# A change to a kernel

A Trainium2 kernel in raw Bass. Each change is traced through the code before it is run; then its result is given, and at the end why.

## The inputs

From the reference program:

~~~python
D_MODEL = 2048
BATCH = 1
SEQ = 512
DEPTH = 1
GRID_W = 64
NA_HEADS = 16
NA_HEAD_DIM = 64
NA_WIDTH = NA_HEADS * NA_HEAD_DIM
NA_WIN_ROWS = 8
NA_WIN_COLS = 16
NA_QBLOCK_COLS = 16
NA_KBLOCK_COLS = NA_QBLOCK_COLS + NA_WIN_COLS
ML_HEADS = 4
ML_HEAD_DIM = 256
ML_WIDTH = ML_HEADS * ML_HEAD_DIM
ML_CHUNK = 128
CONV_WIDTH = 3
D_FF = 5504
LN_EPS = 1e-5
NEG_BIG = -1e30
DEEPNORM_ALPHA = (2 * DEPTH) ** 0.25
DEEPNORM_BETA = (8 * DEPTH) ** -0.25
IN_SIZES = (3 * NA_WIDTH, ML_WIDTH, ML_WIDTH, ML_WIDTH, ML_WIDTH, 4 * ML_HEADS, 2 * D_MODEL)
IN_WIDTH = sum(IN_SIZES)
IN_SPLIT_POINTS = tuple(int(v) for v in np.cumsum(IN_SIZES)[:-1])
kernel_name = "hybrid_natten_mlstm_convglu_deepnorm"
_drawn_inputs = setup_inputs
def setup_inputs(seed: int = 0) -> dict:
    key = jax.random.key(seed)
    ks = jax.random.split(key, 20)
    f32 = jnp.float32
    nrm = lambda k, shape, sc: jax.random.normal(k, shape, f32) * sc
    L = DEPTH
    return {
        "x": nrm(ks[0], (BATCH, SEQ, D_MODEL), 1.0),
        "w_in": nrm(ks[1], (L, D_MODEL, IN_WIDTH), D_MODEL ** -0.5),
        "na_rpb": nrm(ks[2], (L, NA_HEADS, 2 * NA_WIN_ROWS - 1, 2 * NA_WIN_COLS - 1), 0.1),
        "ml_conv_w": nrm(ks[3], (L, CONV_WIDTH, 2 * ML_WIDTH), CONV_WIDTH ** -0.5),
        "ml_conv_b": nrm(ks[4], (L, 2 * ML_WIDTH), 0.02),
        "ml_igate_b": nrm(ks[5], (L, 2 * ML_HEADS), 0.1),
        "ml_fgate_b": jnp.linspace(3.0, 6.0, 2 * ML_HEADS, dtype=f32)[None, :] + nrm(ks[6], (L, 2 * ML_HEADS), 0.1),
        "ml_norm_w": 1.0 + nrm(ks[7], (L, ML_WIDTH), 0.1),
        "w_branch_na": nrm(ks[8], (L, NA_WIDTH, D_MODEL), NA_WIDTH ** -0.5),
        "w_branch_ml": nrm(ks[9], (L, ML_WIDTH, D_MODEL), ML_WIDTH ** -0.5),
        "w_out": nrm(ks[10], (L, D_MODEL, D_MODEL), D_MODEL ** -0.5 * DEEPNORM_BETA),
        "ln1_g": 1.0 + nrm(ks[11], (L, D_MODEL), 0.1),
        "ln1_b": nrm(ks[12], (L, D_MODEL), 0.02),
        "ffn_w_up": nrm(ks[13], (L, D_MODEL, 2 * D_FF), D_MODEL ** -0.5),
        "ffn_conv_w": nrm(ks[14], (L, CONV_WIDTH, D_FF), CONV_WIDTH ** -0.5),
        "ffn_conv_b": nrm(ks[15], (L, D_FF), 0.02),
        "ffn_w_down": nrm(ks[16], (L, D_FF, D_MODEL), D_FF ** -0.5 * DEEPNORM_BETA),
        "ln2_g": 1.0 + nrm(ks[17], (L, D_MODEL), 0.1),
        "ln2_b": nrm(ks[18], (L, D_MODEL), 0.02),
    }
def setup_inputs(seed=0):
    import zlib
    import numpy as np
    out = dict(_drawn_inputs(seed))
    spreads = {}
    factors = {'na_rpb': 8.0,
     'ml_conv_b': 8.0,
     'ml_igate_b': 46.005,
     'ml_norm_w': 3.755,
     'ln1_b': 2.775,
     'ffn_conv_b': 8.0,
     'ln2_b': 2.856}
    for name, (base, spread) in spreads.items():
        noise = np.random.default_rng([zlib.crc32(name.encode()), seed]).standard_normal(out[name].shape)
        drawn = base * np.exp(spread * noise) if base else spread * noise
        out[name] = __import__('jax').numpy.asarray(drawn.astype(out[name].dtype))
    for name, factor in factors.items():
        out[name] = (out[name] * factor).astype(out[name].dtype)
    return out
~~~

## The kernel

This version passes the check below. Parts that the changes do not touch are left out, as marked.

~~~python
import math
import numpy as np
import concourse.bass as bass
from concourse import mybir
from contextlib import ExitStack
F32 = mybir.dt.float32
F32R = mybir.dt.float32r
ACT = mybir.ActivationFunctionType
ALU = mybir.AluOpType
AX = mybir.AxisListType
P = 128
S = 512
D = 2048
KB = D // P
TT = S // P
GRID_W = 64
ROWS = S // GRID_W
# ... lines 18 to 20 left out
STRIP = 8
NJ = GRID_W // QCOLS
KSTART = [min(max(QCOLS * j - WIN_COLS // 2, 0), GRID_W - KCOLS) for j in range(NJ)]
NA_W = 1024
NA_H = 16
ML_W = 1024
ML_H = 4
DFF = 5504
# ... lines 29 to 32 left out
RPB_R, RPB_C = 15, 31
RPB_HEAD = RPB_R * RPB_C
TABLE = 7 * RPB_C + KCOLS + WIN_COLS
PAD = 16
# ... lines 37 to 42 left out
C_MLQ, C_MLK, C_MLV, C_MLO = (3 * NA_W + n * ML_W for n in range(4))
# ... lines 44 to 53 stand in the diff
OPS = (2, 3, 4, 0, 5, 6, 1)
# ... lines 55 to 58 left out
W_STEPS = 2 * W_GROUPS
W_PIECES = ((0, 2), (2, 2))
# ... lines 61 to 66 left out
N_W = 14 * W_STEPS
N_UP = N_W + 7 * FB
# ... lines 69 to 71 left out
N_LEFT = 6
BIAS_DMAS = 2
N_STEPS = 2 * NGROUP
PIECES = ((0, 2), (2, 2), (4, 1))
# ... lines 76 to 78 left out
def regions(held, spare, steps):
    out = []
    for step in range(steps):
        out.append(held)
        q11, q12, q22, q21 = held
        held, spare = (spare, q11, q21, q22), q12
    return out
REGIONS = regions((2, 3, 0, 1), 4, N_STEPS)
W_REGIONS = regions((0, 1, 2, 3), 4, W_STEPS)
# ... lines 88 to 93 left out
PAR_MLW, PAR_MLB, PAR_NW, PAR_G1, PAR_B1 = 0, 48, 64, 72, 88
PAR_FW, PAR_FB = 128, 128 + 3 * FB
PAR_OFF = (0, PAR_FW, PAR_FW + 2 * FB)
FWD_AT = (0, 4, 7, 9)
BWD_AT = (0, 1, 3, 6)
def do(hooks, u):
    for step in hooks.get(u, ()):
# ... lines 101 to 107 left out
def build(nc, x, w_in, na_rpb, ml_conv_w, ml_conv_b, ml_igate_b, ml_fgate_b, ml_norm_w, w_bna, w_bml,
          w_out, ln1_g, ln1_b, w_up, ffn_conv_w, ffn_conv_b, w_down, ln2_g, ln2_b, consts, out):
    ctx = ExitStack()
    with ctx:
        K = 1024
        ARENA = 16640
        def sb(name, shape, offset, dt=F32):
            return nc.alloc_sbuf_tensor_at(name, shape, dt, offset=ARENA + int(offset))
# ... lines 116 to 121 left out
        x_free = sb("x_free", [P, 2, KB, S], 32 * K)
        xt_hi, xt_lo, x_f32 = x_hl[:, 0, :, :], x_hl[:, 1, :, :], x_hl[:, :, :, :].bitcast(F32)
# ... lines 124 to 151 left out
        kt_lo = sb("kt_lo", [P, 2, S], 164 * K, F32R)
# ... lines 153 to 159 stand in the diff
        cv = sb("cv", [P, 2, S], 193 * K)
# ... lines 161 to 173 left out
        gw_tiles = [sb(f"gw{n}", [P, 2, 8, P], at * K, F32R) for n, at in enumerate((16, 24, 160))]
# ... lines 175 to 185 left out
        uw = sb("uw", [P, 3, 2, 8, P], 0, F32R)
        aop = sb("aop", [P, 7, 8, 2, 256], 32 * K, F32R)
        hs = [sb(f"hs{n}", [P, 8, 256], at * K) for n, at in enumerate((24, 160, 8))]
        quad = [[sb(f"quad{n}{q}", [P, 8, P], (at + 4 * q) * K) for q in range(4)] for n, at in enumerate((144, 168))]
# ... lines 190 to 214 left out
        par = sb("par", [P, 3 * P], 202 * K + 512)
# ... lines 216 to 226 left out
        rpb_pad = nc.dram_tensor("rpb_pad", [PAD + NA_H * RPB_HEAD + PAD], F32)
        rdram = nc.dram_tensor("rdram", [ML_H, 2 * S], F32)
# ... lines 229 to 237 stand in the diff
            if o >= 3:
                return x_sum[:, o - 3, k, :, :]
            kb, t = ((k + 8, 0), (k + 8, 1), (k, 0))[o]
            return x_hl[:, :, kb, t * 256:(t + 1) * 256]
        def y_part(j):
            return y_raw[j // 2][:, 2 * (j % 2):2 * (j % 2) + 2, :]
# ... lines 244 to 273 left out
            return step, rest // 2, rest % 2
# ... lines 275 to 283 stand in the diff
                return left_b[:, cols].rearrange("p (b c) -> p b c", b=2), 6
# ... lines 285 to 289 left out
        def uses(step, r):
            return sum(r in held for held in REGIONS[:step + 1])
# ... lines 292 to 304 left out
        ps = ctx.enter_context(nc.psum_tensor("ps", [P, 8, 512], F32))
        x_in = [sem(f"x_in{n}") for n in range(len(X_PIECES))]
        weights_in = [sem(f"weights_in{i}") for i in range(RAW)]
        quad_in = [[sem(f"quad_in{n}{q}") for q in range(4)] for n in range(2)]
        w_quad_in = [sem(f"w_quad_in{n}") for n in range(5)]
        t1_in = [sem(f"t1_in{n}") for n in range(2)]
# ... lines 311 to 313 left out
        w_hi_ready, w_lo_ready, unit_used = sem("w_hi_ready"), sem("w_lo_ready"), sem("unit_used")
# ... lines 315 to 326 left out
        g_out = (s["ident_in"], x_in[0])
        g_in, y_in = (s["wg_in"], s["mask_in"]), (s["const_in"], s["rscr_out"], s["pad_out"], s["gb_in"])
        Y_FROM = (16, 16, 48, 64)
        LATER = {"y_stored": ("par_in", 176), "xs_formed": ("xt_ps", 16), "xs_hi_done": ("xt_hi_done", 16), "xs_lo_done": ("xt_lo_done", 16),
# ... lines 331 to 337 stand in the diff
            free_v bank_read na_qk_done yna_h""".split()
# ... lines 339 to 348 left out
        win = w_in[0]
        @block.sync
        def _(sp):
            def unit(src, shape, u, n, **dims):
# ... lines 353 to 356 left out
                    dst = dst.rearrange(shape, **dims)
# ... lines 358 to 369 stand in the diff
                ml_units(h)
            with sp.Fori(0, 4) as i:
                for k in range(8):
                    unit(wk[:, 4 * (k % 4):4 * (k % 4) + 4, bass.ds(i * 256 + (2 * NA_W + P * (k // 4)), P)], "p (k c) -> p k c",
                         U_NA + i * 24, k, k=4)
# ... lines 375 to 380 left out
            def gate_quadrants(step):
                for q, last_use in ((0, 4), (3, 5), (1, 6), (2, 6)):
# ... lines 383 to 390 left out
                            sp.wait_ge(s["smx_done"], 16)
# ... lines 392 to 423 stand in the diff
                for n, (row, col) in enumerate(((0, 0), (0, 1), (1, 1), (1, 0))):
                    if step == 0:
                        sp.wait_ge(s["g_used"], FROM["g_used"] + N_G)
# ... lines 427 to 446 left out
            def quadrants(step):
# ... lines 448 to 452 left out
                for q, last_use in ((0, 4), (3, 5), (1, 6), (2, 6)):
                    if step >= 2:
                        sp.wait_ge(s["op_lo"], N_W + 7 * (step - 2) + last_use + 1)
                    first = step * P + DFF * (q % 2)
# ... lines 457 to 496 left out
        def _(pool):
# ... lines 498 to 563 left out
            for i in range(1, 4):
# ... lines 565 to 567 left out
# ... lines 568 to 574 stand in the diff
                    for b in range(2):
                        pool.dma_start(x_free[:, 1, 0:4, 256 + b * P:256 + (b + 1) * P], src[b],
                                       accum_op=ALU.add).then_inc((gt1_in[1], s["r_in"])[b], 16)
                    return
                pool.dma_start(gq[step % 2][1][:, :, :], win.rearrange("(k p) c -> p k c", p=P)[:, 0:8, first:first + P],
# ... lines 580 to 586 left out
# ... lines 587 to 598 stand in the diff
                    pool.wait_ge(s["g_lo"], FROM["g_lo"] + N_G)
# ... lines 600 to 603 left out
                pool.dma_start(mg[m % 2][:, :, :], g_dram[m].rearrange("p (g s) -> p g s", g=2)).then_inc(g_in[m % 2], 16)
# ... lines 605 to 610 left out
# ... lines 611 to 617 stand in the diff
# ... lines 618 to 638 left out
            for i, o in enumerate(OPS):
                pool.wait_ge(s["op_used"], w_piece(1, i, 1) + 1)
                w_op(1, o)
# ... lines 642 to 647 stand in the diff
# ... lines 648 to 653 left out
            def add_b11(step):
                pool.wait_ge(quad_in[step % 2][1], quad_count(step))
# ... lines 656 to 719 left out
        def _(act):
# ... lines 721 to 738 left out
            def gate_copy():
                act.wait_ge(s["gate_rows"], 1)
                nc.scalar.activation(gate_parts[:, :], ps[:, 4, :], ACT.Copy).then_inc(s["wg_hi_done"], 1)
# ... lines 742 to 746 left out
            def exp_minus_m():
# ... lines 748 to 755 stand in the diff
                        c = u // 8 - 1
                        for b in range(2):
                            act.wait_ge(s["qk_done"], h * 4 + (2 * c + b + 2))
                            nc.scalar.activation((qt_hi, kt_hi)[c][:, b, :], (qt, kt)[c][:, b, :], ACT.Copy).then_inc(s["qk_hi_done"], 1)
                    if u % 8 == 7:
                        c = u // 8
                        act.wait_ge(unit_used, ub + (8 * (c + 1) + HL))
                        if c < 2:
                            for b in range(2):
# ... lines 765 to 782 stand in the diff
                    act.wait_ge(s["vtr_done"], h + 2)
                    act.wait_ge(s["pv_done"], h * 4 + 1)
                    nc.scalar.activation(vtok_hi[:, :, 0:256], ps[:, 4:6, :].rearrange("p b (t c) -> p (b t) c", t=2),
                                         ACT.Copy).then_inc(s["vtok_done"], 1)
                def decay(c):
                    if c == 0:
                        act.wait_ge(s["rmask_done"], h + 1)
# ... lines 790 to 797 left out
                def weights_hi(c):
# ... lines 799 to 801 left out
                    nc.scalar.activation(wmat_hi[:, 1, bo:bo + (c + 1) * P], wmat[:, 1, bo:bo + (c + 1) * P],
                                         ACT.Copy).then_inc(s["sw_hi_done"], 1)
                def std():
                    act.wait_ge(s["var_done"], h + 1)
                    nc.scalar.activation(rstd[:, :], veps[:, :], ACT.Sqrt).then_inc(s["std_done"], 1)
                return {1: [v_token_major, lambda: decay(0)], 2: [lambda: decay(1)], 3: [lambda: decay(2), lambda: weights_hi(0)],
# ... lines 808 to 814 stand in the diff
                for u in range(8):
                    hi(ub, u8, u + HL)
                    for b, after in enumerate((first_out, 7)):
# ... lines 818 to 824 left out
            def na_qk(i, pr, hooks):
                ub, u8 = i * 24 + U_NA, i * 3 + U_NA // 8
# ... lines 827 to 866 left out
            def gate_hi(n):
# ... lines 868 to 876 left out
                else:
                    act.wait_ge(s["g_formed"], FROM["g_formed"] + 3 * step + {2: 1, 4: 2, 6: 3}[i])
                if n < 2:
                    act.wait_ge(unit_used, U_MG - 2 + HL)
                elif n == 2:
                    act.wait_ge(s["g_used"], FROM["g_used"] + 1)
                elif n == 3:
                    act.wait_ge(s["s_done"], 16)
                else:
                    act.wait_ge(s["g_used"], FROM["g_used"] + n - 2)
                nc.scalar.activation(gate_part(n, 0), src, ACT.Copy).then_inc(s["g_hi"], 1)
# ... lines 888 to 914 left out
            def gate_u3(step):
                act.wait_ge(s["g_used"], FROM["g_used"] + 7 * step + 5)
                if step >= 2:
                    act.wait_ge(g_out[step % 2], 16 * (step // 2 + 1))
                nc.scalar.activation(gate_tile(step), bank_halves(gate_bank(step, 1)), ACT.Copy).then_inc(s["g_u3"], 1)
            def gate_lows(step):
                act.wait_ge(s["g_used"], FROM["g_used"] + 7 * step + 7)
                act.wait_ge(s["g_c22"], FROM["g_c22"] + step + 1)
                nc.scalar.activation(gate_tile(step), gate_pair(step, slice(256, 512)), ACT.Copy).then_inc(s["g_low"], 1)
            def na_sigmoid(step):
                act.wait_ge(s["g_na_sum"], FROM["g_na_sum"] + step + 1)
                nc.scalar.activation(gate_tile(step), gate_tile(step), ACT.Sigmoid).then_inc(s["g_na_sg"], 1)
            def ml_sigmoid(step):
                act.wait_ge(s["g_ml_sum"], FROM["g_ml_sum"] + step + 1)
# ... lines 929 to 940 stand in the diff
# ... lines 941 to 947 left out
                    if i == 2 and step:
                        gate_lows(step - 1)
                    if n >= 2:
                        gate_hi(n)
                    if i == 3 and step:
                        na_sigmoid(step - 1)
# ... lines 954 to 968 stand in the diff
# ... lines 969 to 973 left out
                nc.scalar.activation(dst[:, :, 0, :], mb[:, 0:7, :], ACT.Copy).then_inc(s["a_hi_done"], 1)
            for n in range(len(BRANCH)):
                hi(U_MG, U_MG // 8, n + HL)
# ... lines 977 to 983 stand in the diff
                    first, size = W_PIECES[pc]
                    r = W_REGIONS[step][OPERAND[i]]
                    src = w_region[r][:, first:first + size, :]
# ... lines 987 to 1009 left out
                else:
                    step, i, pc = down_place(n)
                    first, size = PIECES[pc]
# ... lines 1013 to 1205 left out
        def _(dve):
# ... lines 1207 to 1277 left out
            clink = Chain(dve, s["link_conv"])
# ... lines 1279 to 1287 stand in the diff
                        c = u // 8 - 1
# ... lines 1289 to 1292 left out
                    if u in (7, 15):
# ... lines 1294 to 1300 stand in the diff
                            nc.vector.scalar_tensor_tensor(cv[:, b, 0:S - 1], pb[:, 1:S], par[:, bass.ds(blk + (PAR_MLW + 32), 1)],
                                                           cv[:, b, 0:S - 1], ALU.mult, ALU.add).then_inc(s["conv_b"], 1)
# ... lines 1303 to 1309 left out
            def mlstm(h):
# ... lines 1311 to 1319 left out
                def weigh(c):
                    dve.wait_ge(s["e_done"], h * 4 + (c + 1))
                    dve.wait_ge(s["qkt_done"], h * 4 + (c + 2))
                    pb = ps[:, 6 + c % 2, :]
# ... lines 1324 to 1358 left out
                    nc.vector.tensor_scalar(veps[:, :], mv[:, :, 1], EPS, None, ALU.add).then_inc(s["var_done"], 1)
                def standardise():
                    dve.wait_ge(s["std_done"], h + 1)
                    mlink(nc.vector.reciprocal(rstd[:, :], rstd[:, :]))
                    for tc in range(4):
                        ins = nc.vector.tensor_scalar(htok[:, tc, :], htok[:, tc, :], mv[:, tc, 0:1], rstd[:, tc:tc + 1],
                                                      ALU.subtract, ALU.mult)
                    ins.then_inc(s["hn_done"], 1)
# ... lines 1367 to 1374 stand in the diff
                        4: [lambda: weigh(2), lambda: weights_lo(1)], 5: [lambda: weigh(3), lambda: weights_lo(2)],
                        6: [lambda: weights_lo(3)],
                        7: [lambda: normalise(0)], 8: [lambda: normalise(1)], 9: [lambda: normalise(2)],
# ... lines 1378 to 1384 stand in the diff
            def na_units(ub, n, hooks):
                for u in range(8):
                    lo(ub, 8 * n + u + HL)
# ... lines 1388 to 1415 left out
            def qk_low(i, pr, which):
                dve.wait_ge(s["na_qk_hi"], i * 4 + (2 * pr + which + 1))
                dve.wait_ge(s["na_vt_ps"], i + 2)
                pb = by_strip(ps[:, (2, 0)[pr] + which, :])
# ... lines 1420 to 1451 left out
                nc.vector.tensor_tensor(gate_part(n, 1), src, gate_part(n, 0).bitcast(F32), ALU.subtract).then_inc(s["g_lo"], 1)
# ... lines 1453 to 1465 left out
            def gate_form(step, j):
                q11, q12, q21, q22 = [gate_quad(step, q) for q in range(4)]
# ... lines 1468 to 1482 left out
            def ml_c22(step):
                dve.wait_ge(s["g_p5"], FROM["g_p5"] + step + 1)
                dve.wait_ge(s["g_u3"], FROM["g_u3"] + step + 1)
                nc.vector.tensor_tensor(p5g, p5g, gate_tile(step), ALU.subtract).then_inc(s["g_c22"], 1)
            def ml_c12(step):
                dve.wait_ge(s["g_u2"], FROM["g_u2"] + step + 1)
                dve.wait_ge(s["g_used"], FROM["g_used"] + 7 * step + 6)
                nc.vector.tensor_tensor(u2g, bank_halves(gate_bank(step, 2)), u2g, ALU.subtract).then_inc(s["g_c12"], 1)
            def na_sum(step):
                dve.wait_ge(s["g_low"], FROM["g_low"] + step + 1)
                nc.vector.tensor_tensor(gate_tile(step), gate_tile(step), gate_pair(step, slice(0, 256)), ALU.add).then_inc(s["g_na_sum"], 1)
            def ml_sum(step):
                dve.wait_ge(s["g_c22"], FROM["g_c22"] + step + 1)
                dve.wait_ge(s["g_c12"], FROM["g_c12"] + step + 1)
                if step >= 2:
                    dve.wait_ge(g_out[step % 2], 16 * (step // 2 + 1))
                nc.vector.tensor_tensor(val_tile(step), x_free[:, 0, 0:4:2, 256:512], x_free[:, 0, 1:4:2, 256:512],
# ... lines 1500 to 1512 stand in the diff
                        ml_c22(step - 1)
                    if i == 2 and step:
                        na_sum(step - 1)
# ... lines 1516 to 1519 left out
                    if i == 1 and step:
# ... lines 1521 to 1535 stand in the diff
# ... lines 1536 to 1565 left out
            def form(step, j):
                q11, q12, q21, q22 = quad[step % 2]
                if j == 1:
                    quad_ready(step, 3)
                    dve.wait_ge(t1_in[step % 2], quad_count(step))
                    ins = nc.vector.tensor_tensor(q12[:, :, :], q12[:, :, :], q22[:, :, :], ALU.add)
                elif j == 2:
                    quad_ready(step, 0)
                    dve.wait_ge(s["t_formed"], T_W + 3 * step + 1)
                    ins = nc.vector.tensor_tensor(q11[:, :, :], q11[:, :, :], q12[:, :, :], ALU.subtract)
                else:
                    quad_ready(step, 2)
                    dve.wait_ge(s["t_formed"], T_W + 3 * step + 2)
                    ins = nc.vector.tensor_tensor(q12[:, :, :], q12[:, :, :], q21[:, :, :], ALU.add)
                ins.then_inc(s["t_formed"], 1)
            def operand_lo(n):
                dve.wait_ge(s["op_hi"], n + 1)
                if n < N_W:
                    step, i, pc = w_place(n)
                    first, size = W_PIECES[pc]
                    src, w = w_region[W_REGIONS[step][OPERAND[i]]][:, first:first + size, :], dw[:, n % 3, :, :, :]
                elif n < N_UP:
                    step, i = divmod(n - N_W, 7)
                    src, w = quad[step % 2][(0, 1, 1, 2, 0, 3, 1)[i]][:, :, :], uw[:, n % 3, :, :, :]
                elif n < N_UP + N_LEFT:
                    src, w = left_piece(n - N_UP)[0], dw[:, n % 3, :, :, :]
                else:
                    step, i, pc = down_place(n)
                    first, size = PIECES[pc]
                    src, w = region[REGIONS[step][OPERAND[i]]][:, first:first + size, :], dw[:, n % 3, :, 0:size, :]
                nc.vector.tensor_tensor(w[:, 1, :, :], src, w[:, 0, :, :].bitcast(F32), ALU.subtract).then_inc(s["op_lo"], 1)
# ... lines 1597 to 1609 left out
                nc.vector.tensor_tensor(a, a, b, op).then_inc(s["t_formed"], 1)
# ... lines 1611 to 1695 left out
# ... lines 1696 to 1703 stand in the diff
# ... lines 1704 to 1709 left out
                nc.vector.scalar_tensor_tensor(nmu[:, :], mv[:, :, 0], -1.0, rstd[:, :], ALU.mult, ALU.mult).then_inc(ready, 1)
# ... lines 1711 to 1728 left out
            for k in range(8):
# ... lines 1730 to 1732 left out
                if k == 6:
# ... lines 1734 to 1740 stand in the diff
                dve.wait_ge(s["op_used"], N_W + 7 * step + 6)
# ... lines 1742 to 1862 left out
                nc.vector.tensor_tensor(a, a, b, op).then_inc(s["t_formed"], 1)
# ... lines 1864 to 1962 left out
        def _(pe):
# ... lines 1964 to 1972 left out
            def two_by_two(ub, k, ko, bank, act_hi, act_lo):
                unit_ready(ub, k)
                for kk in range(2):
                    for o in range(2):
                        cols = slice((2 * kk + o) * P, (2 * kk + o + 1) * P)
                        kb = 2 * ko + kk
                        last = three(ps[:, bank + o, :], whi[:, k % HL, cols], wlo[:, k % HL, cols],
                                     act_hi[:, kb, :], act_lo[:, kb, :], kb == 0, kb == KB - 1)
                last.then_inc(unit_used, 1)
# ... lines 1982 to 2025 left out
            def exponent_columns():
                pe.wait_ge(s["rows_a"], 1)
                pe.wait_ge(s["em_row"], 1)
                for d in range(2):
                    for c in range(4):
# ... lines 2031 to 2035 left out
# ... lines 2036 to 2047 stand in the diff
                    pe.wait_ge(s["free_v"], h + 2)
                    pe.wait_ge(s["y_mul"], h * 2 + 1)
                    for b in range(2):
                        for c in range(TT):
                            last = transpose(ps[:, 4 + c // 2, (c % 2) * 256 + b * P:(c % 2) * 256 + (b + 1) * P],
                                             vt[:, b, c * P:(c + 1) * P])
# ... lines 2054 to 2065 left out
                def values(tc):
# ... lines 2067 to 2072 left out
                    for d in range(2):
                        cs = list(range(tc + 1)) if d == 0 else list(range(tc, 4))
                        for c in cs:
                            slot = FWD_AT[c] + tc - c if d == 0 else BWD_AT[c] + tc
# ... lines 2077 to 2089 left out
            pe.wait_ge(s["ident_in"], 16)
# ... lines 2091 to 2103 stand in the diff
                    do(hooks, k)
# ... lines 2105 to 2110 left out
            def v_tiles(i):
# ... lines 2112 to 2114 left out
                for t in range(7):
                    first = P * t if t < 4 else ROWS * STRIP + P * (t - 4)
# ... lines 2117 to 2142 left out
            def na_values(i, pr, bank=4):
# ... lines 2144 to 2150 left out
                                      pt[:, hh, 2 * j + half, :], start=half == 0, stop=half == 1)
# ... lines 2152 to 2158 stand in the diff
                na_v(i, plus({0: [lambda: na_values(i - 1, 0)]}, attend(i - 1, 1, 1)))
# ... lines 2160 to 2166 left out
                return mm(ps[:, bank, 0:256], gw(n)[:, 1, k, :], a[:, 0, :], start=False, stop=k == 7, skip_group_check=True)
# ... lines 2168 to 2174 stand in the diff
                    if i == 0:
                        pe.wait_ge(s["g_na_sum"], FROM["g_na_sum"] + step - 1) if step >= 2 else pe.wait_ge(s["pt_done"], 15) if step \
# ... lines 2177 to 2190 left out
                    for part in range(2):
                        if part:
                            pe.wait_ge(s["g_lo"], FROM["g_lo"] + n + 1)
                        for k in range(8):
                            last = gate_block(n, k, part)
                    last.then_inc(s["g_used"], 1)
                    do(hooks, n)
            for n, (m, branch, kq) in enumerate(BRANCH):
                if kq == 0:
# ... lines 2200 to 2210 stand in the diff
                    pe.wait_ge(s["ylo_done"], 4 * branch + 2 * kq + 2)
                y_hi, y_lo = ((yml_hi, yml_lo), (yna_hi, yna_lo))[branch]
                four_by_one(U_MG, n, kq, 8, ps[:, 2 * (m % 4) + branch, :], y_hi, y_lo)
            def add_three(o, a_hi, a_lo, b_hi, b_lo, first, last):
                mm(o, a_hi, b_hi, start=first, stop=False, skip_group_check=True)
# ... lines 2216 to 2269 left out
            for step in range(FB):
                for i in range(7):
# ... lines 2272 to 2282 left out
                        pe.wait_ge(s["u2_copied"], W_STEPS + step + 1)
# ... lines 2284 to 2290 stand in the diff
                        for k in range(8):
# ... lines 2292 to 2380 left out
~~~

## The check

Each version is built for the chip and then run in the instruction-level simulator with its race detector on. The run must end, and the outputs must be finite and agree with the reference within bounds. A version can fail by a data race, a semaphore race, a deadlock, NaN or inf, wrong values, a read of memory that it has not written, or a refusal by the build. The simulator fills memory that was never written with NaN and refuses most reads of bytes that still belong to an earlier tile.

## Change 1, to the kernel above

~~~diff
--- before.py
+++ after.py
@@ -44,10 +44,17 @@
 C_GATE = 3 * NA_W + 4 * ML_W
 C_MERGE = C_GATE + 4 * ML_H
 U_ML = 0
-U_NA = U_ML + ML_H * 32
+U_NA = U_ML + ML_H * 24
 U_MG = U_NA + 4 * 24
 U_END = U_MG + KB * 4
-N_G = 7 * KB
+GS = KB + ML_H
+O_AT = 6
+N_G = 7 * GS
+def g_slot(step):
+    return KB + step - O_AT if O_AT <= step < O_AT + ML_H else step if step < O_AT else step - ML_H
+def g_first(step, right):
+    slot = g_slot(step)
+    return C_MLO + (2 * (slot - KB) + right) * P if slot >= KB else C_MERGE + D * right + slot * P
 BRANCH = [(2 * i + half, branch, kq) for i in range(KB // 2)
           for half, branch in (((0, 0), (1, 0), (0, 1), (1, 1)) if i == 0 else ((0, 0), (0, 1), (1, 0), (1, 1))) for kq in range(2)]
 LAST_UNIT = [max(n for n, (b, _, _) in enumerate(BRANCH) if b == m) for m in range(KB)]
@@ -153,7 +160,6 @@
         qt_hi = sb("qt_hi", [P, 2, S], 189 * K, F32R)
         kt_hi = sb("kt_hi", [P, 2, S], 197 * K, F32R)
         vt = sb("vt", [P, 2, S], 168 * K)
-        ot = sb("ot", [P, 2, S], 172 * K)
         rbc = sb("rbc", [P, 2, S], 181 * K)
         rmask = sb("rmask", [P, 2, S], 185 * K)
         yt = rmask
@@ -229,9 +235,11 @@
         hn_dram = nc.dram_tensor("hn_dram", [S, D], F32).ap()
         h_dram = nc.dram_tensor("h_dram", [S, D], F32).ap()
         y_dram = nc.dram_tensor("y_dram", [P, KB, S], F32).ap()
-        g_dram = nc.dram_tensor("g_dram", [KB, P, 2 * S], F32).ap()
+        g_dram = nc.dram_tensor("g_dram", [GS, P, 2 * S], F32).ap()
         m_dram = nc.dram_tensor("m_dram", [W_PAIRS * W_GROUPS, P, 7 * 512], F32).ap()
         a_dram = nc.dram_tensor("a_dram", [PAIRS * NGROUP, P, 7 * 512], F32).ap()
+        def ml_bank(h, c):
+            return 2 * ((3 * h + c) % 2)
         def gw(n):
             return gw_tiles[0] if n == 0 else gw_tiles[2 - n % 3]
         def x_op(o, k):
@@ -275,9 +283,9 @@
         def in_pair(half):
             return mb[:, 2:8:5, :] if half == 0 else mb[:, 0:2, :]
         def quad_count(step):
-            return 16 * (8 + step // 2 + 1)
+            return 16 * (GS // 2 + step // 2 + 1)
         def region_count(step, r):
-            return 16 * (30 - r // 4 + uses(step, r))
+            return 16 * (22 + GS // 2 - r // 4 + uses(step, r))
         def left_piece(m):
             if m in (2, 5):
                 cols = slice(1024 * (m == 5), 1024 * (m == 5) + 1024)
@@ -331,7 +339,7 @@
                   "g_formed": ("wg_lo_done", 2), "g_hi": ("gate_rows", 2), "g_lo": ("cols_ps", 1), "g_used": ("par_done", 1),
                   "g_seed": ("wg_hi_done", 2), "g_p5": ("em_row", 1), "g_u2": ("exp_fx", 1), "g_u3": ("log_fx", 1),
                   "g_low": ("neg_fx", 1), "g_c22": ("rows_a", 1), "g_c12": ("cols_done", 1), "g_na_sum": ("par_ps", 1),
-                  "g_ml_sum": ("pool_set", 5), "g_na_sg": ("rmask_done", 4), "g_ml_sg": ("var_done", 4)}
+                  "g_ml_sum": ("pool_set", 5), "y_gated": ("std_done", ML_H), "g_na_sg": ("rmask_done", 4), "g_ml_sg": ("var_done", 4)}
         s.update({n: s[first] for n, (first, _) in LATER.items()})
         FROM = {n: count for n, (_, count) in LATER.items()}
         STARTS_AT_ONE = """w_done qk_done vtr_done y_mul pv_done na_vt_ps mix_done qkt_done pv_free
@@ -358,12 +366,12 @@
                 sp.dma_start(dst, src).then_inc(weights_in[n % RAW], 16)
             wk = win.rearrange("(k p) c -> p k c", p=P)
             def ml_units(h):
-                for c, col in enumerate((C_MLQ, C_MLK, C_MLV, C_MLO)):
+                for c, col in enumerate((C_MLQ, C_MLK, C_MLV)):
                     for k in range(8):
                         if isinstance(h, int) and c == 0 and k in X_FIRST:
                             sp.wait_ge(x_in[X_FIRST[k]], 16)
                         unit(wk[:, 2 * k:2 * k + 2, bass.ds(h * 256 + col, 256)], "p (k c) -> p k c",
-                             U_ML + h * 32, 8 * c + k, k=2)
+                             U_ML + h * 24, 8 * c + k, k=2)
             sp.dma_start(ident[:, :], consts[:, 0:P]).then_inc(s["ident_in"], 16)
             ml_units(0)
             with sp.Fori(1, ML_H) as h:
@@ -392,32 +400,32 @@
                     else:
                         sp.wait_ge(s["g_lo"], FROM["g_lo"] + 7 * (step - 2) + last_use + 1)
                     if (step, q) == (1, 1):
-                        src = win[0:1024, C_MERGE + D + step * P:C_MERGE + D + (step + 1) * P].rearrange("(a b p) c -> b p a c", a=4, b=2)
+                        src = win[0:1024, g_first(step, 1):g_first(step, 1) + P].rearrange("(a b p) c -> b p a c", a=4, b=2)
                         for b in range(2):
                             sp.dma_start(x_free[:, 1, 0:4, 256 + b * P:256 + (b + 1) * P],
                                          src[b]).then_inc((gq_in[1][1], x_in[1])[b], 16)
                         continue
-                    first = C_MERGE + D * (q % 2) + step * P
+                    first = g_first(step, q % 2)
                     sp.dma_start(gq[step % 2][q][:, :, :],
                                  wk[:, 8 * (q // 2):8 * (q // 2) + 8, first:first + P]).then_inc(gq_in[step % 2][q], 16)
             def store_gates(step):
                 sp.wait_ge(s["g_na_sg"], FROM["g_na_sg"] + step + 1)
                 sp.wait_ge(s["g_ml_sg"], FROM["g_ml_sg"] + step + 1)
-                sp.dma_start(g_dram[step].rearrange("p (j t) -> p j t", j=4),
+                sp.dma_start(g_dram[g_slot(step)].rearrange("p (j t) -> p j t", j=4),
                              x_free[:, (step + 1) % 2, 4:8, 256:512]).then_inc(g_out[step % 2], 16)
-            for step in range(KB):
+            for step in range(GS):
                 gate_quadrants(step)
                 if step >= 3:
                     store_gates(step - 3)
-            store_gates(KB - 3)
-            sp.wait_ge(s["g_lo"], FROM["g_lo"] + 7 * (KB - 1))
+            store_gates(GS - 3)
+            sp.wait_ge(s["g_lo"], FROM["g_lo"] + 7 * (GS - 1))
             for n, (m, branch, kq) in enumerate(BRANCH):
                 w = (wbm, wbn)[branch]
                 unit(w[:, 4 * kq:4 * kq + 4, m * P:(m + 1) * P], "p (k c) -> p k c", U_MG, n, k=4)
                 if n == RAW - 1:
-                    store_gates(KB - 2)
+                    store_gates(GS - 2)
                 elif n == RAW + 1:
-                    store_gates(KB - 1)
+                    store_gates(GS - 1)
             def w_quadrants(step):
                 g, half = step // 2, step % 2
                 last = w_piece(step - 1, 0, 0)
@@ -568,7 +576,7 @@
                 store_pair(i - 1, 1)
             def add_upper(step):
                 pool.wait_ge(gq_in[step % 2][1], gq_count(step))
-                first = C_MERGE + step * P
+                first = g_first(step, 0)
                 if step == 1:
                     pool.wait_ge(x_in[1], 32)
                     src = win[0:1024, first:first + P].rearrange("(a b p) c -> b p a c", a=4, b=2)
@@ -587,12 +595,12 @@
             pool.wait_ge(s["y_stored"], FROM["y_stored"] + 16 * 12)
             for n in range(2):
                 pool.dma_start(y_raw[n][:, :, :], y_dram[:, 4 * n:4 * n + 4, :]).then_inc(y_in[n], 16)
-            for step in range(3, KB):
+            for step in range(3, GS):
                 add_upper(step)
-            pool.wait_ge(s["g_used"], FROM["g_used"] + 7 * (KB - 1) + 1)
+            pool.wait_ge(s["g_used"], FROM["g_used"] + 7 * (GS - 1) + 1)
             pool.wait_ge(s["yna_h"], 9)
             pool.dma_start(y_raw[2][:, :, :], y_dram[:, 8:12, :]).then_inc(y_in[2], 16)
-            pool.wait_ge(g_out[0], 16 * (KB // 2 + 1))
+            pool.wait_ge(g_out[0], 16 * (GS // 2 + 1))
             pool.dma_start(y_raw[3][:, :, :], y_dram[:, 12:16, :]).then_inc(y_in[3], 16)
             def load_gates(m):
                 if m == 0:
@@ -611,7 +619,7 @@
             def x_piece(h, n):
                 src = x[0, 2 * h * P:(2 * h + 2) * P, n * 512:(n + 1) * 512]
                 pool.dma_start(res_tile(h, n), src.rearrange("(t p) c -> p t c", p=P)).then_inc(res_piece_in[n], 16)
-            pool.wait_ge(g_out[1], 16 * (KB // 2 + 1))
+            pool.wait_ge(g_out[1], 16 * (GS // 2 + 1))
             load_gates(0)
             load_gates(1)
             for p in range(W_PAIRS * W_GROUPS - 1):
@@ -642,6 +650,13 @@
             pool.wait_ge(quad_in[0][1], quad_count(0))
             pool.dma_start(quad[0][1][:, :, :], w_up[0].rearrange("(k p) c -> p k c", p=P)[:, 0:8, 0:P],
                            accum_op=ALU.add).then_inc(t1_in[0], 16)
+            n, q12 = N_W + 1, quad[0][1][:, :, :]
+            pool.wait_ge(t1_in[0], quad_count(0))
+            pool.wait_ge(s["op_hi"], n + 1)
+            pool.wait_ge(s["op_lo"], n)
+            nc.gpsimd.tensor_tensor(uw[:, n % 3, 1, :, :], q12, uw[:, n % 3, 0, :, :].bitcast(F32), ALU.subtract).then_inc(s["op_lo"], 1)
+            pool.wait_ge(quad_in[0][3], quad_count(0))
+            nc.gpsimd.tensor_tensor(q12, q12, quad[0][3][:, :, :], ALU.add).then_inc(s["t_formed"], 1)
             for c in range(4):
                 pool.wait_ge(s["hn_cols_a"], c + 1)
                 pool.wait_ge(s["hn_cols_v"], c + 1)
@@ -748,8 +763,8 @@
                 act.wait_ge(s["rows_a"], 1)
                 nc.scalar.activation(ex[:, :, :], mrow[:, :, :], ACT.Exp, scale=-1.0).then_inc(s["em_row"], 1)
             def ml_projections(h, hooks, first=0):
-                ub, u8 = h * 32 + U_ML, h * 4 + U_ML // 8
-                for u in range(32):
+                ub, u8 = h * 24 + U_ML, h * 3 + U_ML // 8
+                for u in range(24):
                     if u >= first:
                         hi(ub, u8, u + HL)
                     if u in (8, 16):
@@ -765,18 +780,15 @@
                                 blk = h * 2 + (8 * c + b)
                                 act.wait_ge(s["qk_done"], h * 4 + ((1 + b if c else 0) + 1))
                                 act.wait_ge(s["qkt_done"], h * 4 + 1)
-                                nc.scalar.activation(cv[:, b, :], ps[:, 2 * c + b, :], ACT.Identity,
+                                nc.scalar.activation(cv[:, b, :], ps[:, ml_bank(h, c) + b, :], ACT.Identity,
                                                      scale=par[:, bass.ds(blk + (PAR_MLW + 16), 1)],
                                                      bias=par[:, bass.ds(blk + PAR_MLB, 1)]).then_inc(s["conv_a"], 1)
                             for b in range(2):
                                 act.wait_ge(s["conv_b"], h * 4 + (2 * c + b + 1))
                                 nc.scalar.activation(sg[:, b, :], cv[:, b, :], ACT.Sigmoid).then_inc(s["conv_sg"], 1)
-                        elif c == 2:
+                        else:
                             act.wait_ge(s["vtr_done"], h + 1)
-                            nc.scalar.activation(vt[:, :, :], ps[:, 0:2, :], ACT.Copy).then_inc(s["free_v"], 1)
-                        else:
-                            act.wait_ge(s["y_mul"], h * 2 + 1)
-                            nc.scalar.activation(ot[:, :, :], ps[:, 2:4, :], ACT.Sigmoid).then_inc(s["bank_read"], 1)
+                            nc.scalar.activation(vt[:, :, :], ps[:, ml_bank(h, c):ml_bank(h, c) + 2, :], ACT.Copy).then_inc(s["free_v"], 1)
                     do(hooks, u)
             def mlstm(h):
                 def v_token_major():
@@ -808,7 +820,7 @@
                         4: [lambda: decay(3), lambda: weights_hi(1)], 5: [lambda: weights_hi(2)], 6: [lambda: weights_hi(3)],
                         11: [std]}
             ml_projections(0, {4: [gate_weights], 6: [lambda: act.wait_ge(s["par_done"], 1)], 8: [gate_copy], 10: [log1p_exp], 18: [exp_minus_m]}, first=4)
-            with act.Fori(0, ML_H - 1) as h:
+            for h in range(ML_H - 1):
                 ml_projections(h + 1, mlstm(h))
             def na_v(i, hooks, first_out=3):
                 ub, u8 = i * 24 + U_NA, i * 3 + U_NA // 8
@@ -929,12 +941,14 @@
                 nc.scalar.activation(val_tile(step), val_tile(step), ACT.Sigmoid).then_inc(s["g_ml_sg"], 1)
             def y_hi(j):
                 act.wait_ge(y_in[j // 2], Y_FROM[j // 2] + 16)
-                act.wait_ge(s["g_used"], FROM["g_used"] + 7 * (KB - 1) + (2, 5)[j // 4])
+                if j < ML_H:
+                    act.wait_ge(s["y_gated"], FROM["y_gated"] + j + 1)
+                act.wait_ge(s["g_used"], FROM["g_used"] + 7 * (GS - 1) + (2, 5)[j // 4])
                 nc.scalar.activation(y_split(j)[0], y_part(j), ACT.Copy).then_inc(s["yhi_done"], 1)
             tail = softmax(3, 1, 0)
             hooks = plus({1: [lambda: y_out(3, 0)]}, {4: tail[1], 9: tail[2], 8: tail[5], 13: tail[6]}, {15: [lambda: y_out(3, 1, 6)]},
-                         {7 * (KB - 1) + i: [lambda j=j: y_hi(j) for j in js] for i, js in ((4, (0,)), (5, (1, 2)), (6, (3,)))})
-            for step in range(KB):
+                         {7 * (GS - 1) + i: [lambda j=j: y_hi(j) for j in js] for i, js in ((4, (0,)), (5, (1, 2)), (6, (3,)))})
+            for step in range(GS):
                 for i in range(7):
                     n = 7 * step + i
                     if i == 3:
@@ -954,15 +968,15 @@
                     if i == 5 and step:
                         ml_sigmoid(step - 1)
                     do(hooks, n)
-            gate_u3(KB - 1)
+            gate_u3(GS - 1)
             act.wait_ge(s["g_used"], FROM["g_used"] + N_G - 1)
             for k in range(HL):
                 hi(U_MG, U_MG // 8, k)
-            gate_lows(KB - 1)
+            gate_lows(GS - 1)
             for j in range(4, 8):
                 y_hi(j)
-            na_sigmoid(KB - 1)
-            ml_sigmoid(KB - 1)
+            na_sigmoid(GS - 1)
+            ml_sigmoid(GS - 1)
             def pair_hi(p):
                 act.wait_ge(s["s_formed"], p + 1)
                 dst = mh[0]
@@ -977,7 +991,7 @@
                 if n % 8 == 1 and n > 8:
                     pair_hi(n // 8 - 1)
             def loaded(n):
-                return quad_in[n // 4][n % 4], 16 * (30 - n // 4)
+                return quad_in[n // 4][n % 4], 16 * (22 + GS // 2 - n // 4)
             def operand_hi(n):
                 if n < N_W:
                     step, i, pc = w_place(n)
@@ -1279,9 +1293,9 @@
             mlink = Chain(dve, s["link_ml"])
             ML_LINKS = 4 * 5 + 2
             def ml_projections(h, hooks, first=0):
-                ub = h * 32 + U_ML
+                ub = h * 24 + U_ML
                 clink.loop(h * 4)
-                for u in range(32):
+                for u in range(24):
                     if u >= first:
                         lo(ub, u + HL)
                     if u in (8, 16):
@@ -1294,7 +1308,7 @@
                         c = u // 8
                         for b in range(2):
                             blk = h * 2 + (8 * c + b)
-                            pb = ps[:, 2 * c + b, :]
+                            pb = ps[:, ml_bank(h, c) + b, :]
                             dve.wait_ge(s["conv_a"], h * 4 + (2 * c + b + 1))
                             clink(nc.vector.scalar_tensor_tensor(cv[:, b, 1:S], pb[:, 0:S - 1], par[:, bass.ds(blk + PAR_MLW, 1)],
                                                                  cv[:, b, 1:S], ALU.mult, ALU.add))
@@ -1367,8 +1381,8 @@
                 def y_gate():
                     for b in range(2):
                         dve.wait_ge(s["yps_done"], h * 2 + (b + 1))
-                        nc.vector.scalar_tensor_tensor(yt[:, b, :], ps[:, 4 + b, :], par[:, bass.ds(h * 2 + (PAR_NW + b), 1)], ot[:, b, :],
-                                                       ALU.mult, ALU.mult).then_inc(s["y_mul"], 1)
+                        nc.vector.tensor_scalar(yt[:, b, :], ps[:, 4 + b, :], par[:, bass.ds(h * 2 + (PAR_NW + b), 1)], None,
+                                                ALU.mult).then_inc(s["y_mul"], 1)
                 def count_links():
                     assert mlink.k == ML_LINKS
                 return {0: [mask_rows], 1: [v_low], 2: [lambda: weigh(0)], 3: [lambda: weigh(1), lambda: weights_lo(0)],
@@ -1378,7 +1392,7 @@
                         10: [lambda: normalise(3), variance], 12: [standardise], 15: [y_gate, count_links]}
             ml_projections(0, gate_hooks, first=4)
             dve.wait_ge(s["const_in"], 16)
-            with dve.Fori(0, ML_H - 1) as h:
+            for h in range(ML_H - 1):
                 ml_projections(h + 1, mlstm(h))
             nlink = Chain(dve, s["link_na"])
             NA_LINKS = 8
@@ -1500,13 +1514,20 @@
                                         ALU.add).then_inc(s["g_ml_sum"], 1)
             def y_lo(j):
                 dve.wait_ge(s["yhi_done"], j + 1)
-                dve.wait_ge(s["g_used"], FROM["g_used"] + 7 * (KB - 1) + (3, 6)[j // 4])
+                dve.wait_ge(s["g_used"], FROM["g_used"] + 7 * (GS - 1) + (3, 6)[j // 4])
                 high, low = y_split(j)
                 nc.vector.tensor_tensor(low, y_part(j), high.bitcast(F32), ALU.subtract).then_inc(s["ylo_done"], 1)
+            def y_gated(step):
+                j = step - O_AT
+                y = y_part(j).rearrange("p a (b t) -> p (a b) t", b=2)
+                dve.wait_ge(y_in[j // 2], Y_FROM[j // 2] + 16)
+                dve.wait_ge(s["g_na_sg"], FROM["g_na_sg"] + step + 1)
+                dve.wait_ge(s["g_ml_sg"], FROM["g_ml_sg"] + step + 1)
+                nc.vector.tensor_tensor(y, y, x_free[:, (step + 1) % 2, 4:8, 256:512], ALU.mult).then_inc(s["y_gated"], 1)
             tail = softmax(3, 1, 0)
             hooks = plus({2: tail[0], 4: tail[2], 6: tail[1], 9: tail[3]},
-                         {7 * (KB - 1) + i: [lambda j=j: y_lo(j) for j in js] for i, js in ((5, (0,)), (6, (1,)))})
-            for step in range(KB):
+                         {7 * (GS - 1) + i: [lambda j=j: y_lo(j) for j in js] for i, js in ((5, (0,)), (6, (1,)))})
+            for step in range(GS):
                 for i in range(7):
                     n = 7 * step + i
                     if i == 0 and step:
@@ -1521,15 +1542,17 @@
                         ml_c12(step - 1)
                     if i == 2 and step:
                         ml_sum(step - 1)
+                    if i == 6 and O_AT < step <= O_AT + ML_H:
+                        y_gated(step - 1)
                     do(hooks, n)
             y_lo(2)
-            ml_c22(KB - 1)
+            ml_c22(GS - 1)
             y_lo(3)
             for k in range(HL):
                 lo(U_MG, k)
-            ml_c12(KB - 1)
-            na_sum(KB - 1)
-            ml_sum(KB - 1)
+            ml_c12(GS - 1)
+            na_sum(GS - 1)
+            ml_sum(GS - 1)
             for j in range(4, 8):
                 y_lo(j)
             link = Chain(dve, s["link_mg"])
@@ -1696,8 +1719,6 @@
             c12_w(last)
             operand_lo(N_W)
             w_stats(0, 3, s["c12_done"], W_STEPS)
-            operand_lo(N_W + 1)
-            form(0, 1)
             c21_w(last)
             w_stats(1, 2, s["c21_done"], W_STEPS)
             def norm_stats(var, std, ready):
@@ -1734,7 +1755,7 @@
                     operand_lo(N_W + 2)
             def c22(step):
                 dve.wait_ge(s["p5_copied"], W_STEPS + step + 1)
-                dve.wait_ge(s["bank_read"], ML_H + 1 + step + 1)
+                dve.wait_ge(s["bank_read"], step + 2)
                 nc.vector.tensor_tensor(p5c, p5c, gate[:, :], ALU.subtract).then_inc(s["c22_done"], 1)
             def c12(step):
                 dve.wait_ge(s["u2_copied"], W_STEPS + step + 1)
@@ -2036,12 +2057,15 @@
                         last = transpose(ps[:, 4, at:at + 4], ex[:, d, cs], ML_H)
                 last.then_inc(s["cols_ps"], 1)
             def ml_projections(h, hooks, ahead={}):
-                ub = h * 32 + U_ML
-                for c, (free, n) in enumerate((("free_v", 1), ("bank_read", 1), ("conv_b", 2), ("conv_b", 4))):
-                    pe.wait_ge(s[free], h * (1 if c < 2 else 4) + n)
+                ub = h * 24 + U_ML
+                for c in range(3):
+                    if c == 1:
+                        pe.wait_ge(s["free_v"], h + 1)
+                    elif h or c:
+                        pe.wait_ge(s["conv_b"], h * 4 + c)
                     for k in range(8):
                         do(ahead, 8 * c + k)
-                        two_by_two(ub, 8 * c + k, k, 2 * (c % 2), xt_hi, xt_lo)
+                        two_by_two(ub, 8 * c + k, k, ml_bank(h, c), xt_hi, xt_lo)
                         do(hooks, 8 * c + k)
             def mlstm(h):
                 def v_token_major():
@@ -2091,13 +2115,13 @@
             ml_projections(0, {8: [gates], 9: [fold_gates], 20: [exponent_columns]},
                            plus({0: [lambda: x_columns(0)]}, {k: [lambda k=k: x_columns(k + 1)] for k in range(7)}, {7: [columns]}))
             pe.wait_ge(s["cols_done"], 1)
-            with pe.Fori(0, ML_H - 1) as h:
+            for h in range(ML_H - 1):
                 ml_projections(h + 1, mlstm(h))
             def na_v(i, hooks):
                 for k in range(8):
                     if k % 4 == 0:
                         if isinstance(i, int):
-                            pe.wait_ge(s["free_v"], ML_H + 1)
+                            pe.wait_ge(s["conv_b"], 4 * ML_H)
                         else:
                             pe.wait_ge(s["na_qk_done"], i * 4 + k // 4)
                     four_by_one(i * 24 + U_NA, k, k % 4, KB, ps[:, k // 4, :], xt_hi, xt_lo)
@@ -2152,7 +2176,7 @@
                 last.then_inc(s["ypv_done"], 1)
             last_head = mlstm(ML_H - 1)
             na_v(0, {u: f for u, f in last_head.items() if u < 8})
-            pe.wait_ge(s["bank_read"], ML_H + 1)
+            pe.wait_ge(s["free_v"], ML_H + 1)
             na_qk(0, 0, {u - 8: f for u, f in last_head.items() if u >= 8})
             na_qk(0, 1, plus({0: [lambda: v_tiles(0)]}, attend(0, 0, 2)))
             with pe.Fori(1, 4) as i:
@@ -2168,7 +2192,7 @@
             na_values(3, 0)
             tail = attend(3, 1, 0)
             hooks = plus({0: tail[0], 5: tail[4], 10: tail[5]}, {12: [lambda: na_values(3, 1, 6)]})
-            for step in range(KB):
+            for step in range(GS):
                 for i in range(7):
                     n = 7 * step + i
                     pe.wait_ge(s["g_hi"], FROM["g_hi"] + n + 1)
@@ -2200,11 +2224,11 @@
                     if m >= 4:
                         pe.wait_ge(s["mix_done"], m - 2)
                     elif m == 0:
-                        pe.wait_ge(s["g_na_sum"], FROM["g_na_sum"] + KB - 1)
+                        pe.wait_ge(s["g_na_sum"], FROM["g_na_sum"] + GS - 1)
                     elif m == 1:
-                        pe.wait_ge(s["g_na_sum"], FROM["g_na_sum"] + KB) if branch else pe.wait_ge(s["g_c12"], FROM["g_c12"] + KB - 1)
+                        pe.wait_ge(s["g_na_sum"], FROM["g_na_sum"] + GS) if branch else pe.wait_ge(s["g_c12"], FROM["g_c12"] + GS - 1)
                     elif m == 2:
-                        pe.wait_ge(s["g_c12"], FROM["g_c12"] + KB) if branch else pe.wait_ge(s["g_na_sum"], FROM["g_na_sum"] + KB)
+                        pe.wait_ge(s["g_c12"], FROM["g_c12"] + GS) if branch else pe.wait_ge(s["g_na_sum"], FROM["g_na_sum"] + GS)
                     else:
                         pe.wait_ge(s["yna_h"], 9)
                 if m < 2:
@@ -2284,7 +2308,7 @@
                     elif i == 5:
                         pe.wait_ge(s["p5_copied"], W_STEPS + step + 1)
                     elif i == 6:
-                        pe.wait_ge(s["bank_read"], ML_H + 1 + step + 1)
+                        pe.wait_ge(s["bank_read"], step + 2)
                     for part in range(2):
                         if part:
                             pe.wait_ge(s["op_lo"], n + 1)
~~~

### Trace

**Step 1. Hunks in order.**
1. `U_NA` goes from 128 to 96. New: `GS` = 20, `O_AT` = 6, `N_G` = 140, `g_slot`, `g_first`.
2. `ot` is removed.
3. `g_dram` gets 20 slots, and `ml_bank` is added.
4. `quad_count` and `region_count` get new bases.
5. `y_gated` is aliased to `std_done`, from 4.
6. SP: three column groups per head, `g_first` sources, stores to `g_slot(step)`, loops to GS.
7. Pool: `g_first`, GS counts.
8. Pool: two new `tensor_tensor`, incrementing `op_lo` and `t_formed`.
9. ACT `ml_projections`: 24 units, `ml_bank`, the `ot` sigmoid and its `bank_read` increment removed, Python loop.
10. ACT `y_hi` waits on `y_gated`; GS loops; `loaded` base.
11. DVE: 24 units, `ml_bank`, `y_gate` without `ot`, new `y_gated`, GS loops.
12. DVE: `operand_lo(N_W + 1)` and `form(0, 1)` removed; `c22` waits `bank_read` step + 2.
13. PE: new bank waits, `na_v`/`na_qk` waits, GS counts, `bank_read` step + 2.

**Step 2. Slots and columns.** `g_slot` gives 0..5 for steps 0..5, 16..19 for steps 6..9, and 6..15 for steps 10..19. All are distinct and below 20, so `load_gates(m)` finds slots 0..15 written. Step 6 takes `C_MLO` + 0 and + 128, step 9 takes + 768 and + 896: head j's two 128-column blocks. `y_part(j)` is blocks 2j, 2j+1, rearranged to [P,4,256] as (block, token half), the shape of the gate tile. `g_dram[m]` is read as "p (g s)" with g=2, so the tile order is (left/right, half), which agrees.

**Step 3. DMA count constants.** Does the base move with the traffic? Old `region_count` base is 30; the new one is 22 + 10 = 32, where 22 + KB/2 = 30. Old `quad_count` base is 8 = KB/2, new 10. Four more steps give two more loads per parity buffer, so +2 fits both. The raw units drop by 32 on `weights_in`, a separate list. The definitions of `gq_in`, `gt1_in`, `gq_count` and `RAW` are left out. `u8 = h*3 + U_ML//8`, and `U_NA // 8` = 12 is whole.

**Step 4. PSUM banks in the projections.** `ml_bank` gives h=0: 0,2,0; h=1: 2,0,2; h=2: 0,2,0; h=3: 2,0,2. `free_v` starts at one; `conv_b` is not in the printed part of `STARTS_AT_ONE`, and ACT waits `conv_b` ≥ h*4 + 2c + b + 1, so it counts from zero.
- c=0, h=1 writes banks 2,3, last used by h=0, c=1. The wait is `conv_b` ≥ 4, the final DVE read of those banks. ACT's earlier read is covered, since DVE waited on `conv_a`.
- c=1, h=1 writes banks 0,1, last read by the h=0 `vt` copy. The wait `free_v` ≥ 2 is that copy.
- c=2, h=1 writes banks 2,3 of c=0, with `conv_b` ≥ 6 = 4 + 2.
- h=0, c=0 has no predecessor; h=0, c=1 meets the initial `free_v` of 1.
- h=3: `conv_b` ≥ 12, `free_v` ≥ 4, `conv_b` ≥ 14.

`na_v(0)` writes banks 0,1, last used by h=3, c=1, and waits `conv_b` ≥ 16. `na_qk(0, 0)` uses banks 2,3 (per `qk_low`), last read by the h=3 `vt` copy, and `free_v` ≥ 5 is that copy. Each reuse has its wait.

**Step 5. Hook timing with 24 units.** `mlstm(h)` runs inside head h+1 at units up to 15. Is `qt` or `vt` overwritten early? ACT's `vt` copy at u=23 waits `vtr_done` ≥ h+1, and its conv at u=7 waits `qkt_done` ≥ h*4+1; both are unchanged. Hooks at 18 and 20 for h=0 lie below 24. PE's `v_token_major` at unit 0 or 1 of head h+1 waits `free_v` ≥ h+2. ACT issues that copy at u=23 after `unit_used` ≥ ub + 24 + HL, which needs only head h's units given the HL offset used in every such wait. No cycle appears. The removed wait on `y_mul` guarded only `ot`.

**Step 6. `bank_read`.** It starts at one and loses four increments. The old target ML_H + 1 + step + 1 = step + 6 becomes step + 2 on both DVE and PE, a consistent drop of four.

**Step 7. `y_gated` reads.** It runs at i == 6 of steps 7..10 for gate steps 6..9. It waits `y_in[j // 2]` ≥ 32, which Pool loads before `add_upper(3)`, and both sigmoids of that step. `ml_sigmoid(step - 1)` is at i == 5 on ACT, ahead of its wait on `g_hi` for i == 6, so no cycle forms. Both inputs are SBUF fp32 starting at partition 0.

**Step 8. Overwrite of the gate tile.** Can step 8's writers overwrite `x_free[:, 1, 4:8, 256:512]` before `y_gated(6)` has read it?
- `ml_sum(8)` is on DVE after `y_gated(6)`. It waits `g_c22`, a later DVE instruction's completion.
- `gate_u3(8)` on ACT waits `g_used` ≥ 7·8 + 5 = 61 and `g_out`, neither naming `y_gated`. PE's item 60 waits `g_lo` ≥ 61, incremented by DVE in step 8. `y_gated(6)` stands at n = 55, earlier in DVE's queue. The Trainium skill, "PSUM — Partial Sum Buffer", states that the VectorE queue is strict FIFO and that engine-attached increments fire on completion. The later `g_lo` therefore covers the read.
- Step 9's tile is next written by `gate_u3(11)`, which needs `g_lo` ≥ 82, while `y_gated(9)` is at n = 76.

The order is indirect but complete.

**Step 9. The `y_gated` alias.** `std_done` gets one increment per head, four in all, and DVE consumes the last in `standardise`, before it increments to 5..8. `y_hi(j)` waits 4 + j + 1, and `y_lo` follows `yhi_done`. Whether `y_raw[0]`, `y_raw[1]` share bytes with anything new is not affected, since the load point is unchanged.

**Step 10. Pool's `op_lo` increment.** Can DVE and Pool increments be confused? Pool waits `op_lo` ≥ N_W + 1, reached by DVE's `operand_lo(N_W)`, then makes it N_W + 2. DVE's next is `operand_lo(N_W + 2)`, behind `op_hi` ≥ N_W + 3. That operand (i=2) is q12 after `form(0, 1)`, so ACT needs the `t_formed` from Pool's second instruction, which follows the first. ACT's up-projection branch of `operand_hi` is left out. Pool also waits `t1_in[0]`, and `op_hi` ≥ n+1 as `operand_lo` required.

**Step 11. Pool's second instruction.** It writes `q12` in place straight after the first reads it, with no semaphore between. The Trainium skill, "GPSIMD Engine Reference", warns that consecutive Pool instructions do not order different cores; here each core reads then writes its own 16 partitions in its own FIFO order, so the hazard does not cross cores. ACT's read of `q12` is covered by `op_hi`. `quad_ready(0, 3)` is replaced by the `quad_in[0][3]` wait; its body is left out.

**Step 12. `t_formed` order.** Pool must supply T_W + 1. It waits `op_lo` ≥ N_W + 1, and DVE issues `operand_lo(N_W)` after all w-phase operands, which come after their forms. The count before Pool's increment is thus T_W. `form(0, 2)` waits T_W + 1, then rewrites `q11`. The removed calls took DVE waits on `t1_in[0]`, the quad and `op_hi`, all for reads now on Pool.

**Step 13. Deadlock and legality.** Pool blocks before storing `hn` columns until `op_hi` ≥ N_W + 2. DVE formerly blocked on the same value before `c21_w(last)` and the norm, so ACT produces it without those columns. Pool's operands are all SBUF. The output `uw` is float32r, and the Trainium skill does not say whether GpSimd may write that dtype; this stays open. SBUF use shrinks.

**Step 14. Forecast.** Banks, counts and slots agree. The riskiest new access is the in-place Pool write of `q12` after its own read, with no semaphore between. Next comes `gate_u3`'s overwrite after `y_gated`, closed by `pe.wait_ge(s["g_lo"], FROM["g_lo"] + n + 1)`. No printed line leads to a certain fault, so a pass is expected, with a race or a refusal as the remaining risks.

Verdict before the run: it passes the check (chance of passing: 57 in 100).

### Result

The version failed with a data race.

~~~text
RaceCondition: Single-core race (core 0)
WRITE(wlo_51) without proper synchronization with prior op READ(gw1_109) which is PE instruction #5573, but this WRITE is only synchronized with PE instructions through #5572.
Prior Instruction I-18549 :  PE Matmult wait:S[log_fx]>=21 out=[dt.float32@ps_set+1536:[[4096, 128], [1, 512]]] in=[dt.float32r@x_hl_52_set+4352:[[16384, 128], [8192, 2], [1, 256]], dt.float32r@gw1_109_set:[[2048, 128], [1, 128]]] start_tensor_calc=False stop_tensor_calc=False tile_size=(128, 128) tile_position=(0, 0) 
Current Instruction I-9452 : DVE TensorTensor wait:S[w_hi_ready]>=193 out=[dt.float32r@wlo_51_set:[[2048, 128], [1, 512]]] in=[dt.float32@raw_49_set:[[4096, 128], [1, 512]], dt.float32@whi_50_set:[[2048, 128], [1, 512]]] op=AluOpType.subtract  update:S[w_lo_ready]++1
~~~

## Trying a fix

The prior instruction's wait, `log_fx` ≥ 21, is `g_u3` 1 + 20. The matmul is therefore the first of the last gate item, n = 139, #5573. `gw(139)` is `gw_tiles[2 - 139 % 3]`, tile 1 at 24 K, which the message shows sharing bytes with `wlo`. The current instruction waits `w_hi_ready` ≥ 193, so it is DVE's `lo(U_MG, 0)`. Before `hi(U_MG, ...)`, ACT waits only for `g_used` at `N_G - 1`, item 138, ending at #5572; `w_hi_ready` carries just that to DVE. With 112 items the last, 111 % 3 = 0, used the 160 K tile. `N_G = 7 * GS` moved it. A repair can order item 139's reads before `lo`, or put that item back on the 160 K tile. Raising ACT's wait protects `hi` and, through `w_hi_ready`, `lo`, without altering the rotation or the special starts of items 0 to 3.

~~~diff
--- before.py
+++ after.py
@@ -970,5 +970,5 @@
                     do(hooks, n)
             gate_u3(GS - 1)
-            act.wait_ge(s["g_used"], FROM["g_used"] + N_G - 1)
+            act.wait_ge(s["g_used"], FROM["g_used"] + N_G)
             for k in range(HL):
                 hi(U_MG, U_MG // 8, k)
~~~

The full `g_used` count includes item 139's last matmul, and DVE receives that order through `w_hi_ready`, as it received #5572. No cycle is seen: item 139 needs `gate_u3(GS - 1)`, which ACT issues before this wait, and `g_lo`, issued in DVE's gate loop. `gate_lows(GS - 1)` already waits for the same count. The remaining risk is a later fault this one hid, chiefly Pool's new `op_lo` and `t_formed` instructions, whose surroundings are partly left out. Chance of passing: 69 in 100.

The patched version passed the check.

The run confirms that the reported race is gone and that no later fault shows in the simulator; the patched version was not run on a chip. The patch cures the fault: item 139's reads now precede `lo(U_MG, k)`. It gives up the overlap of item 139 with the first `hi(U_MG, ...)` calls, which needed no such order if `whi` lies on tile 0 alone: the old count covered that tile's last reader, item 137. The lines that place `whi` and `wlo` are left out, so this stays likely and not shown. All of the change stays.

## Why change 1 failed

For a matmul's buffer in SBUF, a wait that stops one short of the full count is safe only if the uncovered item's buffer shares no bytes with the next writer, or if other waits, an explicit drain or a barrier put that item before the writer. In the passing kernel the rotation placed that item at 160 K, and that placement was the protection; no semaphore gave it.

A chip is exposed too (not run): the Trainium skill, "Trainium Architecture — The Big Picture", states that engines synchronize only through semaphores.

The trace in hindsight. No step visited `gw(n)`, printed as context in hunk 3, or the wait `FROM["g_used"] + N_G - 1` in hunk 10, as step 1 numbers them. Step 1 recorded "`N_G` = 140" and filed the rest under "GS loops". Step 3 tested the new count only against parity, and step 14 concluded "Banks, counts and slots agree", which is false for the count in this wait. It was assumed that every rotation survived 28 more items, yet 28 % 3 = 1.

`gate_hi` waits on `unit_used` only for n < 2, which hints that tiles 0 and 1 share bytes with the unit buffers.

Step 7 is false in one clause, though its conclusion holds: ACT has no wait on `g_hi` there; ACT increments it and PE waits on it. The trace named no second fault. Step 8 holds by the order that it gives. The build accepted the float32r write on Pool that step 13 left open; its behaviour on a chip was not tested.

To carry over. When a change alters the trip count of a loop whose buffers rotate by `n % k`, recompute which buffer the last items use. Test any following wait that stops short of the full count (here `N_G - 1`) against the next writer of bytes aliased with that buffer.
